# Start-up loads on two DMA queues, PE warm-up matmuls, and a new GpSimd cost model in the static scheduler

A Trainium2 kernel in Tile, reviewed for correctness before it was run.

## The reference

~~~python
import math
import jax, jax.numpy as jnp
from jax import lax
import numpy as np
D_MODEL = 1024
BATCH = 1
SEQ = 512
DEPTH = 2
DEC_BATCH = 1
DEC_SEQ = 64
PAST_LEN = 256
CHUNK = 64
N_PREV_CHUNKS = 8
HEAD_DIM = 64
A_HEADS = 4
REL_CLIP = 128
B_HEADS = 4
B_V_DIM = 2 * HEAD_DIM
C_HEADS = 4
C_Q_LORA = 384
C_KV_LORA = 256
C_NOPE = 64
C_ROPE = 32
C_V = 64
ROPE_THETA = 10000.0
N_MEM = 256
M_HEADS = 4
M_HEAD_DIM = 128
D_FF = 2816
EPS = 1e-6
Q_BLOCK = 128
NEG_INF = -1e30
A_WIDTH = A_HEADS * HEAD_DIM
B_QK_COLS = 4 * B_HEADS * HEAD_DIM
B_WIDTH = B_HEADS * B_V_DIM
C_WIDTH = C_HEADS * C_V
MIX_WIDTH = A_WIDTH + B_WIDTH + C_WIDTH
A_COLS = 3 * A_WIDTH
B_COLS = B_QK_COLS + B_WIDTH
C_COLS = C_Q_LORA + C_KV_LORA + C_ROPE
IN_COLS = A_COLS + B_COLS + C_COLS
M_WIDTH = M_HEADS * M_HEAD_DIM
kernel_name = 'hybrid_streaming_encoder_step'
def rms_norm(x, g):
    xf = x.astype(jnp.float32)
    y = xf * lax.rsqrt(jnp.mean(xf * xf, axis=-1, keepdims=True) + EPS)
    return (y * g.astype(jnp.float32)).astype(x.dtype)
def half_ffn(x, g, w_gate, w_up, w_down):
    h = rms_norm(x, g)
    return 0.5 * ((jax.nn.silu(h @ w_gate) * (h @ w_up)) @ w_down)
def rope(x, pos):
    half = C_ROPE // 2
    inv = ROPE_THETA ** (-jnp.arange(half, dtype=jnp.float32) / half)
    ang = pos.astype(jnp.float32)[:, None] * inv[None, :]
    shape = (ang.shape[0],) + (1,) * (x.ndim - 3) + (half,)
    cos = jnp.cos(ang).reshape(shape)
    sin = jnp.sin(ang).reshape(shape)
    xf = x.astype(jnp.float32)
    x1, x2 = xf[..., :half], xf[..., half:]
    return jnp.concatenate([x1 * cos - x2 * sin, x1 * sin + x2 * cos], axis=-1).astype(x.dtype)
def alibi_slopes(n):
    return jnp.exp2(-8.0 * (jnp.arange(n, dtype=jnp.float32) + 1.0) / n)
def chunk_causal(q_pos, k_pos):
    return (k_pos[None, :] // CHUNK) <= (q_pos[:, None] // CHUNK)
def map_query_blocks(fn, q, q_pos):
    b, s = q.shape[:2]
    nb = s // Q_BLOCK
    qb = jnp.moveaxis(q.reshape((b, nb, Q_BLOCK) + q.shape[2:]), 1, 0)
    pb = q_pos.reshape(nb, Q_BLOCK)
    out = lax.map(lambda a: fn(a[0], a[1]), (qb, pb))
    out = jnp.moveaxis(out, 0, 1)
    return out.reshape((b, s) + out.shape[3:])
def mix_projections(h, pos, p):
    b, t = h.shape[:2]
    u = h @ p['w_in']
    a = u[..., :A_COLS].reshape(b, t, 3, A_HEADS, HEAD_DIM)
    qa = rms_norm(a[:, :, 0], p['a_q_norm'])
    ka = rms_norm(a[:, :, 1], p['a_k_norm'])
    va = a[:, :, 2]
    bqk = u[..., A_COLS:A_COLS + B_QK_COLS].reshape(b, t, 2, B_HEADS, 2, HEAD_DIM)
    qb = rms_norm(bqk[:, :, 0], p['b_q_norm'])
    kb = rms_norm(bqk[:, :, 1], p['b_k_norm'])
    vb = u[..., A_COLS + B_QK_COLS:A_COLS + B_COLS].reshape(b, t, B_HEADS, B_V_DIM)
    c = u[..., A_COLS + B_COLS:]
    c_q = rms_norm(c[..., :C_Q_LORA], p['c_q_lat_norm'])
    c_kv = rms_norm(c[..., C_Q_LORA:C_Q_LORA + C_KV_LORA], p['c_kv_lat_norm'])
    k_pe = rope(c[..., C_Q_LORA + C_KV_LORA:], pos)
    qc = (c_q @ p['c_w_uq']).reshape(b, t, C_HEADS, C_NOPE + C_ROPE)
    qc = jnp.concatenate([qc[..., :C_NOPE], rope(qc[..., C_NOPE:], pos)], axis=-1)
    qc = rms_norm(qc, p['c_q_norm'])
    return qa, ka, va, qb, kb, vb, qc, c_kv, k_pe
def band_attention(q, k, v, q_pos, k_pos, rel_table):
    s = jnp.einsum('bqhd,bkhd->bhqk', q, k).astype(jnp.float32) * (HEAD_DIM ** -0.5)
    rel = jnp.clip(q_pos[:, None] - k_pos[None, :], -REL_CLIP, REL_CLIP) + REL_CLIP
    s = s + rel_table.astype(jnp.float32)[:, rel]
    qc = q_pos[:, None] // CHUNK
    kc = k_pos[None, :] // CHUNK
    vis = (k_pos[None, :] >= 0) & (kc <= qc) & (kc >= qc - N_PREV_CHUNKS)
    prob = jax.nn.softmax(jnp.where(vis, s, NEG_INF), axis=-1)
    return jnp.einsum('bhqk,bkhd->bqhd', prob.astype(v.dtype), v)
def band_attention_prompt(q, k, v, rel_table):
    b, s = q.shape[:2]
    nc = s // CHUNK
    reach = N_PREV_CHUNKS * CHUNK
    band = reach + CHUNK
    pad = ((0, 0), (reach, 0), (0, 0), (0, 0))
    kp = jnp.pad(k, pad)
    vp = jnp.pad(v, pad)
    idx = jnp.arange(nc)[:, None] * CHUNK + jnp.arange(band)[None, :]
    kb = kp[:, idx]
    vb = vp[:, idx]
    qb = q.reshape(b, nc, CHUNK, A_HEADS, HEAD_DIM)
    q_pos = jnp.arange(s).reshape(nc, CHUNK)
    k_pos = idx - reach
    out = jax.vmap(band_attention, in_axes=(1, 1, 1, 0, 0, None), out_axes=1)(qb, kb, vb, q_pos, k_pos, rel_table)
    return out.reshape(b, s, A_HEADS, HEAD_DIM)
def diff_lambda(b_lambda, lam_init):
    lf = b_lambda.astype(jnp.float32)
    return jnp.exp(jnp.sum(lf[0] * lf[1])) - jnp.exp(jnp.sum(lf[2] * lf[3])) + lam_init
def diff_attention(q, k, v, q_pos, k_pos, lam):
    s = jnp.einsum('bqhjd,bkhjd->bjhqk', q, k).astype(jnp.float32) * (HEAD_DIM ** -0.5)
    dist = jnp.abs(q_pos[:, None] - k_pos[None, :]).astype(jnp.float32)
    s = s - alibi_slopes(B_HEADS)[:, None, None] * dist
    s = jnp.where(chunk_causal(q_pos, k_pos), s, NEG_INF)
    prob = jax.nn.softmax(s, axis=-1)
    a = prob[:, 0] - lam * prob[:, 1]
    return jnp.einsum('bhqk,bkhe->bqhe', a.astype(v.dtype), v)
def mla_keys(c_kv, k_pe, w_ukv, k_norm):
    b, t = c_kv.shape[:2]
    kv = (c_kv @ w_ukv).reshape(b, t, C_HEADS, C_NOPE + C_V)
    k = jnp.concatenate([kv[..., :C_NOPE], jnp.broadcast_to(k_pe[:, :, None, :], (b, t, C_HEADS, C_ROPE))], axis=-1)
    return rms_norm(k, k_norm), kv[..., C_NOPE:]
def latent_attention(q, k, v, q_pos, k_pos):
    s = jnp.einsum('bqhd,bkhd->bhqk', q, k).astype(jnp.float32) * ((C_NOPE + C_ROPE) ** -0.5)
    prob = jax.nn.softmax(jnp.where(chunk_causal(q_pos, k_pos), s, NEG_INF), axis=-1)
    return jnp.einsum('bhqk,bkhd->bqhd', prob.astype(v.dtype), v)
def merge_heads(oa, ob, oc, b_sub_norm, w_out, lam_init):
    b, t = oa.shape[:2]
    ob = rms_norm(ob, b_sub_norm) * (1.0 - lam_init)
    o = jnp.concatenate([oa.reshape(b, t, A_WIDTH), ob.reshape(b, t, B_WIDTH), oc.reshape(b, t, C_WIDTH)], axis=-1)
    return o @ w_out
def memory_kv(mem, p):
    b, m = mem.shape[:2]
    mn = rms_norm(mem, p['mem_norm_m'])
    k = rms_norm((mn @ p['mem_w_k']).reshape(b, m, M_HEADS, M_HEAD_DIM), p['mem_k_norm'])
    v = (mn @ p['mem_w_v']).reshape(b, m, M_HEADS, M_HEAD_DIM)
    return k, v
def memory_attention(x, k, v, p):
    b, t = x.shape[:2]
    q = (rms_norm(x, p['mem_norm_x']) @ p['mem_w_q']).reshape(b, t, M_HEADS, M_HEAD_DIM)
    q = rms_norm(q, p['mem_q_norm'])
    s = jnp.einsum('bqhd,bmhd->bhqm', q, k).astype(jnp.float32) * (M_HEAD_DIM ** -0.5)
    prob = jax.nn.softmax(s, axis=-1)
    o = jnp.einsum('bhqm,bmhd->bqhd', prob.astype(v.dtype), v)
    return o.reshape(b, t, M_WIDTH) @ p['mem_w_o']
def prompt_layer(x, mem, p, lam_init):
    s = x.shape[1]
    pos = jnp.arange(s)
    x = x + half_ffn(x, p['ffn1_norm'], p['ffn1_w_gate'], p['ffn1_w_up'], p['ffn1_w_down'])
    h = rms_norm(x, p['mix_norm'])
    qa, ka, va, qb, kb, vb, qc, c_kv, k_pe = mix_projections(h, pos, p)
    oa = band_attention_prompt(qa, ka, va, p['a_rel_bias'])
    lam = diff_lambda(p['b_lambda'], lam_init)
    ob = map_query_blocks(lambda qq, qp: diff_attention(qq, kb, vb, qp, pos, lam), qb, pos)
    kc, vc = mla_keys(c_kv, k_pe, p['c_w_ukv'], p['c_k_norm'])
    oc = map_query_blocks(lambda qq, qp: latent_attention(qq, kc, vc, qp, pos), qc, pos)
    x = x + merge_heads(oa, ob, oc, p['b_sub_norm'], p['w_out'], lam_init)
    mk, mv = memory_kv(mem, p)
    x = x + memory_attention(x, mk, mv, p)
    x = x + half_ffn(x, p['ffn2_norm'], p['ffn2_w_gate'], p['ffn2_w_up'], p['ffn2_w_down'])
    reach = min(N_PREV_CHUNKS * CHUNK, s)
    return x, (ka[:, s - reach:], va[:, s - reach:], kb, vb, c_kv, k_pe, mk, mv)
def sample_layer(x, p, lam_init, ca_k, ca_v, cb_k, cb_v, cc_kv, cc_kpe, cm_k, cm_v):
    n = x.shape[1]
    past = cb_k.shape[1]
    a_len = ca_k.shape[1]
    pos = past + jnp.arange(n)
    x = x + half_ffn(x, p['ffn1_norm'], p['ffn1_w_gate'], p['ffn1_w_up'], p['ffn1_w_down'])
    h = rms_norm(x, p['mix_norm'])
    qa, ka, va, qb, kb, vb, qc, c_kv, k_pe = mix_projections(h, pos, p)
    a_pos = jnp.concatenate([past - a_len + jnp.arange(a_len), pos])
    oa = band_attention(qa, jnp.concatenate([ca_k, ka], axis=1), jnp.concatenate([ca_v, va], axis=1), pos, a_pos, p['a_rel_bias'])
    k_pos = jnp.arange(past + n)
    lam = diff_lambda(p['b_lambda'], lam_init)
    ob = diff_attention(qb, jnp.concatenate([cb_k, kb], axis=1), jnp.concatenate([cb_v, vb], axis=1), pos, k_pos, lam)
    kc, vc = mla_keys(jnp.concatenate([cc_kv, c_kv], axis=1), jnp.concatenate([cc_kpe, k_pe], axis=1), p['c_w_ukv'], p['c_k_norm'])
    oc = latent_attention(qc, kc, vc, pos, k_pos)
    x = x + merge_heads(oa, ob, oc, p['b_sub_norm'], p['w_out'], lam_init)
    x = x + memory_attention(x, cm_k, cm_v, p)
    x = x + half_ffn(x, p['ffn2_norm'], p['ffn2_w_gate'], p['ffn2_w_up'], p['ffn2_w_down'])
    return x, (ka, va, kb, vb, c_kv, k_pe)
def setup_inputs(seed: int = 0) -> dict:
    key = jax.random.key(seed)
    keys = jax.random.split(key, 64)
    counter = [0]
    def nrm(shape, scale=1.0):
        k = keys[counter[0]]
        counter[0] += 1
        return scale * jax.random.normal(k, shape, jnp.float32)
    def gain(n):
        return 1.0 + nrm((DEPTH, n), 0.02)
    def mat(fan_in, fan_out):
        return nrm((DEPTH, fan_in, fan_out), fan_in ** -0.5)
    a_len = min(N_PREV_CHUNKS * CHUNK, PAST_LEN)
    return {
        'x_prompt': nrm((BATCH, SEQ, D_MODEL)),
        'x_sample': nrm((DEC_BATCH, DEC_SEQ, D_MODEL)),
        'mem_prompt': nrm((BATCH, N_MEM, D_MODEL)),
        'cache_a_k': nrm((DEPTH, DEC_BATCH, a_len, A_HEADS, HEAD_DIM)),
        'cache_a_v': nrm((DEPTH, DEC_BATCH, a_len, A_HEADS, HEAD_DIM)),
        'cache_b_k': nrm((DEPTH, DEC_BATCH, PAST_LEN, B_HEADS, 2, HEAD_DIM)),
        'cache_b_v': nrm((DEPTH, DEC_BATCH, PAST_LEN, B_HEADS, B_V_DIM)),
        'cache_c_kv': nrm((DEPTH, DEC_BATCH, PAST_LEN, C_KV_LORA)),
        'cache_c_kpe': nrm((DEPTH, DEC_BATCH, PAST_LEN, C_ROPE)),
        'cache_mem_k': nrm((DEPTH, DEC_BATCH, N_MEM, M_HEADS, M_HEAD_DIM)),
        'cache_mem_v': nrm((DEPTH, DEC_BATCH, N_MEM, M_HEADS, M_HEAD_DIM)),
        'ffn1_norm': gain(D_MODEL),
        'ffn1_w_gate': mat(D_MODEL, D_FF),
        'ffn1_w_up': mat(D_MODEL, D_FF),
        'ffn1_w_down': mat(D_FF, D_MODEL),
        'mix_norm': gain(D_MODEL),
        'w_in': mat(D_MODEL, IN_COLS),
        'a_q_norm': gain(HEAD_DIM),
        'a_k_norm': gain(HEAD_DIM),
        'a_rel_bias': nrm((DEPTH, A_HEADS, 2 * REL_CLIP + 1), 0.1),
        'b_q_norm': gain(HEAD_DIM),
        'b_k_norm': gain(HEAD_DIM),
        'b_lambda': nrm((DEPTH, 4, HEAD_DIM), 0.1),
        'b_sub_norm': gain(B_V_DIM),
        'c_q_lat_norm': gain(C_Q_LORA),
        'c_kv_lat_norm': gain(C_KV_LORA),
        'c_w_uq': mat(C_Q_LORA, C_HEADS * (C_NOPE + C_ROPE)),
        'c_w_ukv': mat(C_KV_LORA, C_HEADS * (C_NOPE + C_V)),
        'c_q_norm': gain(C_NOPE + C_ROPE),
        'c_k_norm': gain(C_NOPE + C_ROPE),
        'w_out': mat(MIX_WIDTH, D_MODEL),
        'mem_norm_x': gain(D_MODEL),
        'mem_w_q': mat(D_MODEL, M_WIDTH),
        'mem_q_norm': gain(M_HEAD_DIM),
        'mem_norm_m': gain(D_MODEL),
        'mem_w_k': mat(D_MODEL, M_WIDTH),
        'mem_w_v': mat(D_MODEL, M_WIDTH),
        'mem_k_norm': gain(M_HEAD_DIM),
        'mem_w_o': mat(M_WIDTH, D_MODEL),
        'ffn2_norm': gain(D_MODEL),
        'ffn2_w_gate': mat(D_MODEL, D_FF),
        'ffn2_w_up': mat(D_MODEL, D_FF),
        'ffn2_w_down': mat(D_FF, D_MODEL),
    }
def reference(x_prompt, x_sample, mem_prompt, cache_a_k, cache_a_v, cache_b_k, cache_b_v,
              cache_c_kv, cache_c_kpe, cache_mem_k, cache_mem_v,
              ffn1_norm, ffn1_w_gate, ffn1_w_up, ffn1_w_down, mix_norm, w_in,
              a_q_norm, a_k_norm, a_rel_bias, b_q_norm, b_k_norm, b_lambda, b_sub_norm,
              c_q_lat_norm, c_kv_lat_norm, c_w_uq, c_w_ukv, c_q_norm, c_k_norm, w_out,
              mem_norm_x, mem_w_q, mem_q_norm, mem_norm_m, mem_w_k, mem_w_v, mem_k_norm, mem_w_o,
              ffn2_norm, ffn2_w_gate, ffn2_w_up, ffn2_w_down):
    xp, xs = x_prompt, x_sample
    prompt_states = [[] for _ in range(8)]
    sample_states = [[] for _ in range(6)]
    for l in range(DEPTH):
        p = {
            'ffn1_norm': ffn1_norm[l], 'ffn1_w_gate': ffn1_w_gate[l], 'ffn1_w_up': ffn1_w_up[l],
            'ffn1_w_down': ffn1_w_down[l], 'mix_norm': mix_norm[l], 'w_in': w_in[l],
            'a_q_norm': a_q_norm[l], 'a_k_norm': a_k_norm[l], 'a_rel_bias': a_rel_bias[l],
            'b_q_norm': b_q_norm[l], 'b_k_norm': b_k_norm[l], 'b_lambda': b_lambda[l],
            'b_sub_norm': b_sub_norm[l], 'c_q_lat_norm': c_q_lat_norm[l],
            'c_kv_lat_norm': c_kv_lat_norm[l], 'c_w_uq': c_w_uq[l], 'c_w_ukv': c_w_ukv[l],
            'c_q_norm': c_q_norm[l], 'c_k_norm': c_k_norm[l], 'w_out': w_out[l],
            'mem_norm_x': mem_norm_x[l], 'mem_w_q': mem_w_q[l], 'mem_q_norm': mem_q_norm[l],
            'mem_norm_m': mem_norm_m[l], 'mem_w_k': mem_w_k[l], 'mem_w_v': mem_w_v[l],
            'mem_k_norm': mem_k_norm[l], 'mem_w_o': mem_w_o[l],
            'ffn2_norm': ffn2_norm[l], 'ffn2_w_gate': ffn2_w_gate[l], 'ffn2_w_up': ffn2_w_up[l],
            'ffn2_w_down': ffn2_w_down[l],
        }
        lam_init = 0.8 - 0.6 * math.exp(-0.3 * l)
        xp, sp = prompt_layer(xp, mem_prompt, p, lam_init)
        xs, ss = sample_layer(xs, p, lam_init, cache_a_k[l], cache_a_v[l], cache_b_k[l], cache_b_v[l],
                              cache_c_kv[l], cache_c_kpe[l], cache_mem_k[l], cache_mem_v[l])
        for lst, arr in zip(prompt_states, sp):
            lst.append(arr)
        for lst, arr in zip(sample_states, ss):
            lst.append(arr)
    pak, pav, pbk, pbv, pckv, pckpe, pmk, pmv = [jnp.stack(s) for s in prompt_states]
    sak, sav, sbk, sbv, sckv, sckpe = [jnp.stack(s) for s in sample_states]
    return (xp, xs, pak, pav, pbk, pbv, pckv, pckpe, pmk, pmv, sak, sav, sbk, sbv, sckv, sckpe)
_drawn_inputs = setup_inputs
def setup_inputs(seed=0):
    import zlib
    import numpy as np
    out = dict(_drawn_inputs(seed))
    spreads = {}
    factors = {'ffn1_norm': 4.296,
     'a_q_norm': 8.0,
     'a_k_norm': 3.004,
     'a_rel_bias': 8.0,
     'b_q_norm': 4.702,
     'b_sub_norm': 4.129,
     'c_q_lat_norm': 8.0,
     'c_kv_lat_norm': 2.768,
     'c_q_norm': 8.0,
     'c_k_norm': 8.0,
     'mem_norm_x': 8.0,
     'mem_q_norm': 8.0,
     'mem_norm_m': 2.86,
     'mem_k_norm': 2.906,
     'ffn2_norm': 5.56,
     'cache_a_k': 8.0,
     'cache_a_v': 8.0}
    for name, (base, spread) in spreads.items():
        noise = np.random.default_rng([zlib.crc32(name.encode()), seed]).standard_normal(out[name].shape)
        drawn = base * np.exp(spread * noise) if base else spread * noise
        out[name] = __import__('jax').numpy.asarray(drawn.astype(out[name].dtype))
    for name, factor in factors.items():
        out[name] = (out[name] * factor).astype(out[name].dtype)
    return out
~~~

## The kernel before

This version passed the check below.

Parts that the change does not touch are left out, as marked.

~~~python
import heapq
import math
from contextlib import ExitStack
import numpy as np
import concourse.bass as bass
import concourse.tile as tile
from concourse import mybir
F32 = mybir.dt.float32
F32R = mybir.dt.float32r
AF = mybir.ActivationFunctionType
ALU = mybir.AluOpType
AX = mybir.AxisListType
D = 1024
DEPTH = 2
SP = 512
SS = 64
T = SP + SS
PAST = 256
NK = D // 128
DFF = 2816
NMEM = 256
HALVES = ((0, 288), (288, 288))
FFN_CHUNKS = ((0, 2), (2, 2), (4, 2), (6, 2), (8, 3))
GROUPS = 6
A_COLS = 768
C0 = 768 + 1536
KPE0 = C0 + 384 + 256
BIG = 1e30
EPS = 1e-6
LN_EXP = "natural_log_exp_and_others"
SILU = "silu_and_others"
GAINS = {}
# ... lines 33 to 41 left out
GCOLS = _n
# ... lines 43 to 58 left out
PLAIN = 4
FFN_STEPS = ffn_steps()
# ... lines 61 to 118 left out
OUT_ORDER = [6, 7, 0, 1, 2, 3, 4, 5]
PLAN = weight_plan()
UNIT_BLOCKS = [cols if ks is None else [(k, c) for c in cols for k in ks] for _, _, ks, cols in PLAN]
UNIT_COLS = [sum(len(c) for _, c in blocks) for blocks in UNIT_BLOCKS]
UNIT_OFF = np.concatenate([[0], np.cumsum(UNIT_COLS)]) * 128
HOPS = {
    ("ACT", "ACT"): 153, ("ACT", "DVE"): 142, ("ACT", "PE"): 265, ("ACT", "POOL"): 200,
    ("DVE", "ACT"): 125, ("DVE", "DVE"): 127, ("DVE", "PE"): 260, ("DVE", "POOL"): 160,
    ("PE", "ACT"): 197, ("PE", "DVE"): 197, ("PE", "PE"): 0,
    ("POOL", "ACT"): 80, ("POOL", "DVE"): 80, ("POOL", "POOL"): 100, ("POOL", "PE"): 250,
}
ENGINES = ("PE", "ACT", "DVE", "POOL", "SP")
class Tile:
    def __init__(self, tag, shape, dtype, name):
        self.tag, self.shape, self.dtype, self.name = tag, tuple(shape), dtype, name
        self.accesses = []
        self.left = 0
        self.last = 0.0
        self.real = None
    def view(self):
        dims, st = [], 1
        for n in reversed(self.shape[1:]):
            dims.insert(0, (n, st))
            st *= n
        return View(self, (0, self.shape[0]), 0, dims, self.dtype, ())
class View:
    def __init__(self, tile, part, off, dims, dtype, path):
        self.tile, self.part, self.off, self.dims, self.dtype, self.path = tile, part, off, dims, dtype, path
    @property
    def shape(self):
        return (self.part[1] - self.part[0],) + tuple(n for n, _ in self.dims)
    def size(self):
        n = 1
        for d, _ in self.dims:
# ... lines 153 to 188 left out
class Program:
    def __init__(self):
        self.ops = []
        self.pos = 0.0
        self.shift = 0.0
        self.tiles = []
        self.free_reach = ("wcd", "xbh", "xbl")
        self.shared = True
        self.extra = {"DVE": 300.0}
        self.quota = {"wcd": 3}
        self.reach = {"s": (-12000.0, 3000.0), "b": (-4000.0, 4000.0)}
    def tile(self, tag, shape, dtype, name):
        t = Tile(tag, shape, dtype, name)
        self.tiles.append(t)
        return t.view()
    def op(self, costs, calls, outs, ins, extra=0.0, dma=False):
        o = Op()
        o.dma = dma
        sb = 0 if dma else sum(1 for v in ins if isinstance(v, View) and v.tile.tag != "sm" and v.size() > 1)
        o.port = [e for e in costs if sb >= {"DVE": 2, "POOL": 1}.get(e, 99)]
        o.calls, o.costs, o.extra, o.prio = calls, costs, extra, self.pos + self.shift
        deps, tiles = {}, {}
        for write, views in ((False, ins), (True, outs)):
            for v in views:
                if not isinstance(v, View):
# ... lines 214 to 216 left out
                for w, x, c in t.accesses:
                    if x is not o and (w or write) and c[0] < b[1] and b[0] < c[1] and c[2] < b[3] and b[2] < c[3]:
                        deps[id(x)] = (x, deps.get(id(x), (0, False))[1] or (w and not write))
                if write:
                    t.accesses = [(w, x, c) for w, x, c in t.accesses
# ... lines 222 to 229 left out
        for x, _ in o.deps:
            x.users.append(o)
        o.done = False
        self.ops.append(o)
        if "PE" in costs:
            self.pos += costs["PE"]
    def order(self, slots, window=60000.0, depth=24):
# ... lines 237 to 277 left out
        while len(out) < len(self.ops):
# ... lines 279 to 290 left out
                        continue
                    seen.append(item)
                    if item[0] > limit:
                        break
                    t = estimate(o, e)
                    if t is None:
                        continue
                    if len(o.costs) > 1:
                        mine = t + o.costs[e] + self.extra.get(e, 0.0)
                        if any(e2 != e and estimate(o, e2) + o.costs[e2] + self.extra.get(e2, 0.0) < mine for e2 in o.costs):
                            continue
                    if pick is None or t < pick[0] - 1.0:
                        pick = (t, o)
                        if t <= free[e] + 1.0:
                            break
                for item in seen:
                    heapq.heappush(h, item)
                if pick is not None and (best is None or pick[0] < best[0]):
                    best = (*pick, e)
            if best is None:
                names = {}
                for t in self.tiles:
                    if id(t) in place and t.left:
                        names.setdefault(t.tag, {}).setdefault(t.name, 0)
                        names[t.tag][t.name] += 1
                raise RuntimeError(f"no instruction can go on; tiles held: {names}")
            t, o, e = best
            for x in o.tiles:
                if x.tag is not None and id(x) not in place:
                    heapq.heappop(avail[x.tag])
                    held[x.name] = held.get(x.name, 0) + 1
                if id(x) not in place:
                    place[id(x)] = True
            end = t + o.costs[e]
            free[e] = end
            if e in o.port:
                port = end
            o.ends = (e, end)
            o.done = True
            out.append((o, e))
            if o.dma:
                dma = max(end + 650.0, dma) + o.extra
                late = 1900.0 if e == "SP" else 3900.0
                o.extra = dma + late - end
                end = dma + late
            for x in o.tiles:
                x.last = max(x.last, end)
                x.left -= 1
                if not x.left and x.tag is not None:
                    heapq.heappush(avail[x.tag], x.last)
                    held[x.name] -= 1
            for u in o.users:
                u.wait -= 1
                if not u.wait:
                    push(u)
        self.total = max(free.values())
        return out
    def issue(self, order, nc, make):
        eng = {"PE": nc.tensor, "ACT": nc.scalar, "DVE": nc.vector, "POOL": nc.gpsimd, "SP": nc.sync}
        def real(v):
            if not isinstance(v, View):
                return v
            if v.tile.real is None:
                v.tile.real = make(v.tile)
            return v.real()
        for o, e in order:
            for fn, k in o.calls[e] if isinstance(o.calls, dict) else o.calls:
                getattr(eng[e], fn)(**{n: real(v) for n, v in k.items()})
def in_psum(v):
    return v.tile.tag == "sm"
def act_cost(src, extra=0):
    return (51 if in_psum(src) else 94) + 0.833 * src.size() + 92 * extra
def pool_cost(n):
    return 250 + 4.5 * n
def copy_cost(src):
    return 66 + (1.04 if in_psum(src) else 0.52) * src.size()
class Trunk:
    N_S = 47
    N_B = 11
    STAGE = 2
    WB = 8
    def __init__(self, a):
        self.a = a
        self.p = Program()
        self.unit = 0
        self.table = self.p.tile(None, [1, 1], F32, "table")
        self.table_name = None
        self.lastw = None
    def new(self, tag, shape, dt, nm):
        return self.p.tile(tag, shape, dt, nm)
    def const(self, shape, dt, nm):
        return self.p.tile(None, shape, dt, nm)
    def sl(self, dt=F32, nm="s"):
        return self.new("s", [128, T], dt, nm)
    def bl(self, dt=F32R, nm="b"):
        return self.new("b", [128, 1024], dt, nm)
    def tiny(self, nm="t"):
        return self.new("tiny", [128, 4], F32, nm)
    def bank(self, nm="pb"):
        return self.new("sm", [128, 512], F32, nm)
    OPEN = ("P", "Y")
    def mms(self, items, side=1):
        cost, calls, outs, ins = 0.0, [], [], []
        for out, lhsT, rhs, start, stop, tr in items:
            n = rhs.size()
            m = lhsT.size()
            if tr:
                cost += 109
            elif rhs.dtype == F32:
                cost += 2 * max(2 * n / 2.4, 107) + 6
            else:
                cost += max(0.4375 * n + 7, 60 if lhsT is self.lastw else (109 if m > 64 else 60))
            self.lastw = lhsT
            calls.append(("matmul", dict(out=out, lhsT=lhsT, rhs=rhs, start=start, stop=stop,
                                         **({"is_transpose": True} if tr else {}),
                                         **({"skip_group_check": True} if out.tile.name in self.OPEN else {}))))
            outs.append(out)
            ins += [lhsT, rhs]
        self.p.op({"PE": cost / side}, calls, outs, ins)
    def mm(self, out, lhsT, rhs, start=True, stop=True, transpose=False):
        self.mms([(out, lhsT, rhs, start, stop, transpose)])
    def act(self, out, in_, func, scale=1.0, bias=None, accum_out=None):
        k = dict(out=out, in_=in_, func=func)
        if bias is not None:
            k["bias"] = bias
        if accum_out is not None:
            k["accum_out"] = accum_out
        if not (isinstance(scale, float) and scale == 1.0):
            k["scale"] = scale
        c = act_cost(in_, isinstance(scale, View) + (bias is not None) + (accum_out is not None))
        tab = [self.table] if func in (AF.Exp, AF.Ln, AF.Silu) else []
        self.p.op({"ACT": c}, [("activation", k)], [out, accum_out], [in_, scale, bias] + tab)
    def vop(self, engs, rate, fn, outs, ins, **k):
        n = max(x.size() for x in ins if isinstance(x, View))
        costs = {}
        for e in engs.split("|"):
            costs[e] = 65 + rate * n if e == "DVE" else pool_cost(n)
        self.p.op(costs, [(fn, k)], outs, ins)
    def tt(self, out, a, b, op, eng="DVE"):
        self.vop(eng, 1.045, "tensor_tensor", [out], [a, b], out=out, in0=a, in1=b, op=op)
    def stt(self, out, in0, scalar, in1, op0, op1):
        c = 65 + 1.045 * in0.size() + (62 if isinstance(scalar, View) else 0)
        self.p.op({"DVE": c}, [("scalar_tensor_tensor", dict(out=out, in0=in0, scalar=scalar, in1=in1, op0=op0, op1=op1))],
                  [out], [in0, scalar, in1])
    def ts(self, out, in0, scalar, op):
        self.vop("DVE", 0.65, "tensor_scalar", [out], [in0, scalar], out=out, in0=in0, scalar1=scalar, scalar2=None, op0=op)
    def red(self, out, in_, op, negate=False):
        self.vop("DVE", 1.045, "tensor_reduce", [out], [in_], out=out, in_=in_, op=op, axis=AX.X,
                 **({"negate": True} if negate else {}))
    def recip(self, out, in_):
        self.vop("DVE", 6.3, "reciprocal", [out], [in_], out=out, in_=in_)
    def copy(self, out, in_):
        self.p.op({"DVE": copy_cost(in_), "POOL": 120 + 3.34 * in_.size()}, [("tensor_copy", dict(out=out, in_=in_))], [out], [in_])
    def memset(self, out, v, eng="DVE"):
        c = 65 + 0.5 * out.size()
        self.p.op({eng: c}, [("memset", dict(ap=out, constant=v))], [out], [])
    def load(self, out, src):
        self.p.op({"SP": 475.0}, [("dma_start", dict(out=out, in_=src))], [out], [], out.size() * 4 * out.shape[0] / 360.0, True)
    def store(self, dst, src):
        self.p.op({"SP": 475.0}, [("dma_start", dict(out=dst, in_=src))], [], [src], src.size() * 4 * src.shape[0] / 360.0, True)
    def gather(self, out, src):
        self.p.op({"POOL": 1000.0}, [("dma_start", dict(out=out, in_=src, accum_op=ALU.add))], [out], [out],
                  out.size() * 8 * out.shape[0] / 360.0, True)
    def hi(self, hi, src):
        self.p.op({"ACT": act_cost(src), "DVE": copy_cost(src)},
                  {"ACT": [("activation", dict(out=hi, in_=src, func=AF.Copy))],
                   "DVE": [("tensor_copy", dict(out=hi, in_=src))]}, [hi], [src])
    def sq(self, out, src):
        n = src.size()
        tt = [("tensor_tensor", dict(out=out, in0=src, in1=src, op=ALU.mult))]
        self.p.op({"ACT": act_cost(src), "DVE": 65 + 1.045 * n, "POOL": pool_cost(n)},
                  {"ACT": [("activation", dict(out=out, in_=src, func=AF.Square))], "DVE": tt, "POOL": tt}, [out], [src, src])
    def rowscale(self, out, src, s):
        n = src.size()
        self.p.op({"ACT": act_cost(src, 1), "DVE": 130 + 0.52 * n},
                  {"ACT": [("activation", dict(out=out, in_=src, func=AF.Copy, scale=s))],
                   "DVE": [("tensor_scalar", dict(out=out, in0=src, scalar1=s, scalar2=None, op0=ALU.mult))]}, [out], [src, s])
    def split2(self, hi, lo, src, eng="DVE|POOL"):
        self.hi(hi, src)
        self.tt(lo, src, hi, ALU.subtract, eng)
    def use_table(self, name):
        if self.table_name != name:
            self.p.op({"ACT": 1283.0}, [("preload_act_table_set", dict(set_name=name))], [self.table], [])
            self.table_name = name
    LR = slice(0, 288), slice(288, 576)
    AHEAD = 9000.0
    def ahead(self):
        return -self.AHEAD * self.p.pos / (self.p.pos + self.AHEAD) - 900.0
    def unit_source(self):
        u = self.unit
        self.unit += 1
        return self.a["wf"][int(UNIT_OFF[u]):int(UNIT_OFF[u + 1])].rearrange("(p c) -> p c", p=128), UNIT_COLS[u], u
    def fetch(self):
        src, n, u = self.unit_source()
        st = self.new("stage", [128, 1536], F32, "stage")
        step = n if u else n // 2
        for c in range(0, n, step):
            self.p.shift += 5.0 * c
            self.load(st[:, c:c + step], src[:, c:c + step])
            self.p.shift -= 5.0 * c
        return st[:, :n], u, src
    def parts(self, src):
        n = src.size()
        hi, lo = self.new("hi", [128, 512], F32R, "whi"), self.new("lo", [128, 512], F32R, "wlo")
        self.split2(hi[:, :n], lo[:, :n], src, "DVE")
        return hi, lo
    def take(self):
        p = self.p
        keep, p.shift = p.shift, self.ahead()
        st, u, _ = self.fetch()
        n = UNIT_COLS[u]
        hl = [self.parts(st[:, c:min(n, c + 512)]) for c in range(0, n, 512)]
        p.shift = keep
        out = []
        c = 0
# ... lines 506 to 515 left out
    def wino(self, movs, sinks):
        p = self.p
        n = 128 * len(movs)
        def ahead(f, *k, early=0.0):
            keep, p.shift = p.shift, self.ahead() - early
            r = f(*k)
            p.shift = keep
            return r
        def load():
            raw, _, src = self.fetch()
            c31 = self.bl(F32, "wcd")[:, :2 * n]
            self.load(c31, src[:, n:3 * n])
            src, _, _ = self.unit_source()
            self.gather(c31, src)
            return raw, c31
        def sums(raw, c31):
# ... lines 532 to 534 left out
            return c4, c2
        raw, c31 = ahead(load, early=self.EARLY)
        w = {}
        def split(names, src):
# ... lines 539 to 541 left out
        def product(ps, nm, i, first, last):
            hi, lo = w[nm]
            for k, mov in enumerate(movs):
                xhi, xlo = mov[i]
                o = slice(128 * k, 128 * k + 128)
                self.mms([(ps, lhs[:, o], x, first and k == 0 and j == 0, last and k == len(movs) - 1 and j == 2, False)
                          for j, (lhs, x) in enumerate(((hi, xhi), (hi, xlo), (lo, xhi)))])
        both = 2 * n <= 512
# ... lines 550 to 553 left out
        P = self.bank("P")[:, :288]
        product(P, "a11", 0, True, False)
        sinks[0](P)
        if not both:
            split(("a12",), raw[:, :n])
        Q = self.bank("Q")[:, :288]
        product(Q, "a12", 1, True, True)
        sinks[1](Q)
        c4, c2 = ahead(sums, raw, c31)
        if both:
            split(("c4", "c2"), raw[:, :2 * n])
        else:
            split(("c2",), c2)
        product(P, "c2", 4, False, False)
        sinks[2](P)
        if both:
# ... lines 570 to 572 left out
        Y = self.bank("Y")[:, :288]
        product(Y, "c3", 5, True, False)
        if not both:
            split(("c1",), c31[:, n:])
        product(P, "c1", 3, False, False)
        sinks[3](P, Y)
        if not both:
            split(("c4",), c4)
        product(P, "c4", 2, False, True)
        sinks[4](P)
        split(("a22",), raw[:, 2 * n:])
        product(Y, "a22", 6, False, True)
        sinks[5](Y)
    EARLY = 3000.0
    def rows2(self):
        m1, m2, w = self.sl(nm="c1"), self.sl(nm="c2"), self.sl(nm="cw1")
        y = self.sl(nm="cw2")
        L, R = self.LR
        ACT = lambda out: lambda ps: self.act(out, ps, AF.Copy)
# ... lines 592 to 598 left out
    def down2(self, movs, xa, xb):
        L, R = self.LR
        w, v = self.sl(nm="dw1"), self.sl(nm="dw2")
        E = "DVE|POOL"
# ... lines 603 to 612 left out
    WADD = "DVE|POOL"
    def gemm(self, nm, w, mov, halves=HALVES, M=128, hook=None):
        n = len(w)
        def step(ps, k, c0, nn):
            whi, wlo = w[k]
            xhi, xlo = mov[k]
            self.mms([(ps[:M, :nn], lhs, x[:, c0:c0 + nn], k == 0 and i == 0, k == n - 1 and i == 2, False)
                      for i, (lhs, x) in enumerate(((whi, xhi), (whi, xlo), (wlo, xhi)))])
        if hook:
            banks = [self.bank(nm) for _ in halves]
            for k in range(n):
                for ps, (c0, nn) in zip(banks, halves):
                    step(ps, k, c0, nn)
            hook()
        for h, (c0, nn) in enumerate(halves):
            if hook:
                ps = banks[h]
            else:
                ps = self.bank(nm)
                for k in range(n):
                    step(ps, k, c0, nn)
# ... lines 634 to 637 left out
            self.tt(t[:M, c], x, self.rb[:M, c], ALU.mult)
        return t
    def gain(self, name, l, j=0, rows=slice(0, 128)):
        c = l * GCOLS + GAINS[name][0] + j
        return self.gains[rows, c:c + 1]
    def stat(self, rs, sq, ones, inv, pieces, rows, krows):
        parts = sq if isinstance(sq, tuple) else (sq,)
        ones = ones[0 if len(parts) > 1 else 1]
        for c0, n in pieces:
            ps = self.bank("st")
            self.mms([(ps[:rows, :n], ones[:krows, :rows], x[:krows, c0:c0 + n], i == 0, i == len(parts) - 1, False)
                      for i, x in enumerate(parts)])
            self.act(rs[:rows, c0:c0 + n], ps[:rows, :n], AF.Ln, scale=inv, bias=self.eps[:rows, :])
        c0 = pieces[0][0]
        c1 = pieces[-1][0] + pieces[-1][1]
        self.act(rs[:rows, c0:c1], rs[:rows, c0:c1], AF.Exp, scale=-0.5)
    def square(self, t, rows=128, cols=T):
        hi, lo = self.sl(F32R, nm="sqh"), self.sl(F32R, nm="sql")
        f = self.sl(nm="sqf")
        self.act(hi[:rows, :cols], t[:rows, :cols], AF.Square)
        self.sq(f[:rows, :cols], t[:rows, :cols])
        self.tt(lo[:rows, :cols], f[:rows, :cols], hi[:rows, :cols], ALU.subtract, "DVE|POOL")
        return (hi, lo), f
    def hv(self, t):
        return t[:, :T].split(2)
    def setup(self):
        a, c = self.a, self.const
        self.x = [c([128, T], F32, f"x{m}") for m in range(NK)]
        self.gains = c([128, DEPTH * GCOLS], F32, "gains")
        self.ident = c([128, 128], F32, "ident")
        onesf = c([128, 128], F32, "onesf")
        blkf = c([128, 128], F32, "blkf")
        self.ones = (c([128, 128], F32R, "onesr"), onesf)
        self.blk = (c([128, 128], F32R, "blkr"), blkf)
        self.stack2 = c([128, 64], F32, "stack2")
        self.eps = c([128, 1], F32, "eps")
        self.rb = c([128, T], F32, "rb")
        self.rm = c([128, NMEM], F32, "rm")
        self.mlam = c([128, 64], F32, "mlam")
        self.lamt = c([128, 8], F32, "lamt")
        self.ones96 = (c([128, 128], F32R, "ones96"), None)
        self.qbd = [[c([128, 128], F32R, f"qbd{i}{j}") for j in range(2)] for i in range(2)]
        self.use_table(LN_EXP)
        for m in range(NK):
            self.p.shift = 740.0 * m - 1000.0
            self.load(self.x[m], a["x"][m])
            if m == 0:
                self.load(self.gains, a["gains"])
        self.memset(onesf, 1.0)
        self.memset(self.eps, EPS)
        self.p.shift = 100000.0
        for i in range(2):
            for j in range(2):
                self.memset(self.qbd[i][j].bitcast(F32), 0.0, "POOL")
        self.memset(self.ones96[0].bitcast(F32), 1.0, "POOL")
        self.memset(self.ones96[0].bitcast(F32)[32:64], 0.0, "POOL")
        self.load(self.ident, a["ident"])
        self.load(blkf, a["blk"])
        self.load(self.stack2, a["stack2"])
        for r, f in (self.ones, self.blk):
            self.act(r, f, AF.Copy)
        for l in range(DEPTH):
            lam_init = 0.8 - 0.6 * math.exp(-0.3 * l)
            for name, f, j in (("a_q_norm", -0.125, 0), ("b_q_norm", -0.125, 0), ("c_q_norm", -(96 ** -0.5), 0),
                               ("c_q_norm", -(96 ** -0.5), 1), ("mem_q_norm", 128 ** -0.5, 0), ("b_sub_norm", 1.0 - lam_init, 0)):
                g = self.gain(name, l, j)
                self.ts(g, g, float(f), ALU.mult)
        self.p.shift = 0.0
    def combine_x(self, m, norm, l):
        t1, t2 = self.sl(nm="xt"), self.sl(nm="xt")
        self.stt(t1, self.x[m], self.gain(norm, l, m), self.rb, ALU.mult, ALU.mult)
        self.stt(t2, self.x[m + 1], self.gain(norm, l, m + 1), self.rb, ALU.mult, ALU.mult)
        b = self.bl(nm="xbh"), self.bl(nm="xbl")
        self.xc.append(self.combine(t1, t2, [x[:, :576] for x in b], [x[:, 576:864] for x in b], "x"))
    def combine(self, t1, t2, b, q, nm):
        L, R = self.LR
        E = "DVE|POOL"
        t3, t4 = self.sl(nm=nm + "t"), self.sl(nm=nm + "t")
        s = self.sl(F32R, nm=nm + "sh"), self.sl(F32R, nm=nm + "sl")
        r = self.sl(F32R, nm=nm + "rh"), self.sl(F32R, nm=nm + "rl")
        self.split2(*s, t2, E)
        self.tt(t3[:, L], t1[:, R], t2[:, R], ALU.subtract, E)
        self.tt(t1[:, R], t1[:, L], t1[:, R], ALU.subtract, E)
        self.split2(*b, t1, E)
        self.tt(t3[:, R], t3[:, L], t1[:, L], ALU.subtract, E)
        self.split2(*r, t3, E)
        self.tt(t4[:, L], t2[:, L], t3[:, R], ALU.add, E)
        self.split2(*q, t4[:, L], E)
        cut = lambda y, c: (y[0][:, c:c + 288], y[1][:, c:c + 288])
        return [cut(b, 0), cut(s, 0), cut(s, 288), cut(b, 288), cut(r, 288), cut(r, 0), tuple(q)]
    def combine_h(self, t1, t2):
        b = self.sl(F32R, nm="hbh"), self.sl(F32R, nm="hbl")
        q = self.sl(F32R, nm="hq")
        return self.combine(t1, t2, b, [q[:, c] for c in self.LR], "h")
    def finish_x(self, m, norm, l, late=None):
        x = self.x[m]
        if m == 0:
# ... lines 735 to 741 left out
        self.xg[m] = (hi, lo)
        keep = self.p.shift
        self.p.shift += late or self.SQ_LATE
        if m == 0:
            self.act(self.accsq, x, AF.Square)
        else:
            sq = self.sl(nm="sq")
            self.act(sq, x, AF.Square)
            self.tt(self.accsq, self.accsq, sq, ALU.add, "DVE|POOL")
        self.p.shift = keep
    SQ_LATE = 2500.0
    def norm_x(self):
        self.use_table(LN_EXP)
        self.stat(self.rb, self.accsq, self.ones, 1.0 / D, HALVES, 128, 128)
    def ffn(self, l, f, nxt):
        movs, parts, gates = {}, {}, {}
        def gated(t1, t2, eng="DVE|POOL"):
            self.act(t1, t1, AF.Silu)
            self.tt(t2, t1, t2, ALU.mult, eng)
            return t2
        for n, (kind, i) in enumerate(FFN_STEPS):
            if kind == "tile":
                def hook():
                    self.norm_x()
                    self.use_table(SILU)
                t1 = self.scaled(self.gemm("g", self.take()[0], self.xg, hook=None if n else hook), "t1")
                t2 = self.scaled(self.gemm("u", self.take()[0], self.xg), "t2")
# ... lines 769 to 794 left out
    def chain_k(self, l, g, t, gname, ones, dim):
# ... lines 796 to 802 left out
        cs = self.sl(nm="cache")
        self.load(cs[:, :512], self.a["ckv"][l, g])
        self.split2(hi[:, T:T + PAST], lo[:, T:T + PAST], cs[:, 0:256])
        self.split2(vhi[:, 640:896], vlo[:, 640:896], cs[:, 256:512])
        self.data["v", g] = (vhi, vlo)
        self.data["k", g] = (hi, lo)
    def transposes(self, items):
        self.mms([(o, i, self.ident[:i.shape[0], :i.shape[0]], True, True, True) for o, i in items])
    def chain_v(self, l, g, t):
        self.store(self.a["o_v"][l, g], t)
        vhi, vlo = self.data["v", g]
        ps = self.bank("vt")
        self.transposes([(ps[:, b * 128:b * 128 + 128], t[:, b * 128:b * 128 + 128]) for b in range(4)])
        self.split2(vhi[:, 0:512], vlo[:, 0:512], ps, "DVE")
        ps = self.bank("vt2")
        self.transposes([(ps[0:64, 0:128], t[:, 512:576])])
        self.split2(vhi[0:64, 512:640], vlo[0:64, 512:640], ps[0:64, 0:128], "DVE")
# ... lines 820 to 833 left out
    def chain_kpe(self, l, t):
# ... lines 835 to 840 left out
        self.store(self.a["o_kpe"][l], self.kpe[64:96, 0:T])
        self.load(self.kpe[64:96, T:T + PAST], self.a["ckpe"][l])
    LANES = (96, 128)
    def evac_uq(self, l, h, w, mov):
# ... lines 845 to 868 left out
    def chain_cv(self, l, p, parts):
        vhi, vlo = self.bl(nm="cvhi"), self.bl(nm="cvlo")
        t = parts[0][0]
        ps = self.bank("cvt")
        self.transposes([(ps[:, b * 128:b * 128 + 128], t[:, b * 128:b * 128 + 128]) for b in range(4)])
        self.split2(vhi[:, 0:512], vlo[:, 0:512], ps, "DVE")
        t = parts[1][0]
        ps = self.bank("cvt2")
        self.transposes([(ps[0:64, 0:128], t[:, 0:64])]
                        + [(ps[:, 128 + b * 128:256 + b * 128], t[:, 64 + b * 128:192 + b * 128]) for b in range(2)])
# ... lines 879 to 881 left out
    PAIRS = ((0, 0), (0, 1), (1, 0))
    def scores(self, ps, q, k, rows, qc, kc):
        return [(ps, q[a][rows, qc[0]:qc[1]], k[b][rows, kc[0]:kc[1]], i == 0, i == 2, False)
                for i, (a, b) in enumerate(self.PAIRS)]
    def softmax(self, p, ps, rows=128, strip=None):
# ... lines 887 to 897 left out
    def load_strip(self, src, cols, negate):
        t = self.sl(nm="strip")
        self.load(t[:, :cols], src)
        if negate:
            self.act(t[:, :cols], t[:, :cols], AF.Copy, scale=-1.0)
        return t[:, :cols]
    def prompt(self, kind, heads, V, O):
        strips = []
        for _, _, src in heads:
            strip = self.maskc if src is None else self.load_strip(src, SP, kind == "A")
            if kind == "A":
                self.memset(strip[0:64, 448:512], BIG)
            strips.append(strip)
        P, half = [{} for _ in heads], [None] * len(heads)
        for i in range(4):
            nk = 128 * (i + 1)
            jobs = []
            for h, (maps, _, _) in enumerate(heads):
# ... lines 916 to 921 left out
                for j, (q, k, rows) in enumerate(maps):
                    ps = self.bank("S")
                    jobs.append((h, j, ps, self.scores(ps[:, :nk], self.data[q], self.data[k], rows,
                                                       (128 * i, 128 * i + 128), (0, nk))))
            self.mms([x for xs in zip(*(items for _, _, _, items in jobs)) for x in xs], len(jobs))
            for h, j, ps, _ in jobs:
                p = P[h][i]
# ... lines 929 to 936 left out
        for h, (_, orow, _) in enumerate(heads):
            PT, half = {}, None
            for j in range(4):
                n = 512 - 128 * j
                ps = self.bank("T")
                self.transposes([(ps[:, 128 * (i - j):128 * (i - j) + 128], P[h][i][:, 128 * j:128 * j + 128]) for i in range(j, 4)])
                if j in (1, 3):
# ... lines 944 to 947 left out
                self.split2(*PT[j], ps[:, :n], "DVE")
            ps = self.bank("O")
            for j in range(4):
                self.mms([(ps[:, 128 * j:512], vh[a][:, 128 * j:128 * j + 128], PT[j][b], j == 0 and i == 0, j == 3 and i == 2, False)
                          for i, (a, b) in enumerate(self.PAIRS)])
            self.act(O[orow, 0:SP], ps[orow, :], AF.Copy)
    def sample(self, kind, q, k, V, O, strip_src):
        M = 128
# ... lines 956 to 959 left out
        p = self.sl(nm="ps")[:M, :320]
        ps = self.bank("SS")
        if kind == "C":
            z = self.sl(F32R, nm="cqs")
            items = []
            for x in range(2):
                self.memset(z[:, 256 * x + 64:256 * x + 192].bitcast(F32), 0.0, "POOL")
                for j in range(2):
                    r = slice(0, self.LANES[j])
                    self.copy(z[r, 256 * x + 192 * j:256 * x + 192 * j + 64], self.data[q[0], q[1] + j][x][r, 512:576])
            for j in range(2):
                qq = [z[:, 256 * x + 128 * j:256 * x + 128 * j + 128] for x in range(2)]
                items += self.scores(ps[:M, :320], qq, self.data[k[0], k[1] + j], slice(0, self.LANES[j]), (0, 128), (512, 832))
            self.mms([(o, a, b, i == 0, i == 5, t) for i, (o, a, b, _, _, t) in enumerate(items)])
        else:
            qq, kk = self.data[q], self.data[k]
            qs = self.qbd[self.nqbd % 2]
            self.nqbd += 1
            for x in range(2):
                for h in range(2):
                    r = slice(64 * h, 64 * h + 64)
                    self.copy(qs[x][r, 64 * h:64 * h + 64], qq[x][r, 512:576])
            self.mms(self.scores(ps[:M, :320], qs, kk, slice(0, 128), (0, 128), (512, 832)))
        s = self.softmax(p, ps[:M, :320], rows=M, strip=strip)
        self.rowscale(p, p, s[:M, 2:3])
        ps = self.bank("TS")
        rhs = self.mlam if kind == "B" else self.ident[:M, :M]
        self.mms([(ps[:n, b * tn:b * tn + tn], p[:, c:c + n], rhs, True, True, kind != "B")
                  for b, (c, n) in enumerate(((0, 64), (64, 128), (192, 128)))])
        hl = self.sl(F32R, nm="pts")
# ... lines 990 to 993 left out
        vh, pt = self.data[V], (hi, lo)
        ps = self.bank("OS")
        self.mms([(ps[:, :tn], vh[x][:n, 512 + 128 * b:640 + 128 * b], pt[y][:n, b * tn:b * tn + tn],
                   b == 0 and i == 0, b == 2 and i == 2, False)
                  for b, n in enumerate((64, 128, 128)) for i, (x, y) in enumerate(self.PAIRS)])
        if kind == "B":
            self.act(O[:, SP:T], ps[:, :64], AF.Copy)
        else:
            for h in range(2):
                r = slice(64 * h, 64 * h + 64)
                self.act(O[r, SP:T], ps[r, 64 * h:64 * h + 64], AF.Copy)
    def lam(self, l):
        lam_init = 0.8 - 0.6 * math.exp(-0.3 * l)
        t = self.sl(nm="lam")
        self.load(t[:, :256], self.a["b_lambda"][l].partition_broadcast(128))
        d = self.lamt
        for i in range(2):
# ... lines 1011 to 1016 left out
    def mix(self, l):
# ... lines 1018 to 1021 left out
        O = {}
        oT = {}
        R = (slice(0, 64), slice(64, 128))
# ... lines 1025 to 1059 left out
        self.rope = self.sl(nm="rope")
        self.load(self.rope, a["rope"])
        self.maskc = self.sl(nm="maskc")[:, :SP]
        self.load(self.maskc, a["maskc"])
        self.kpe = self.bl(F32, "kpe")
        self.memset(self.kpe[96:128], 0.0, "POOL")
# ... lines 1066 to 1081 left out
        KH = ((0, 512), (512, 320))
# ... lines 1083 to 1118 left out
    def mem_kv(self, l):
        a = self.a
        MH = ((0, NMEM),)
# ... lines 1122 to 1173 left out
    def attend_mem(self, h):
        q, k, v = self.data["mq", h], self.mk[h], self.mv[h]
        full = slice(0, 128)
        P = {}
# ... lines 1178 to 1197 left out
        PT = {}
# ... lines 1199 to 1251 left out
def build(tc, a):
# ... lines 1253 to 1256 left out
    with ExitStack() as ctx:
        pool = lambda n, **k: ctx.enter_context(tc.tile_pool(name=n, bufs=1, **k))
        sb, ps = pool("sb"), pool("ps", space=bass.MemoryType.PSUM)
        def make(v):
            p = ps if v.tag == "sm" else sb
            if v.tag is None:
                return p.tile(list(v.shape), v.dtype, name=v.name)
            return p.tile(list(v.shape), v.dtype, tag=v.tag, bufs=slots[v.tag], name=v.name)
        with tc.manual_schedule():
            t.p.issue(order, tc.nc, make)
OUTS = {
# ... lines 1268 to 1384 left out
def kernel(**inputs):
# ... lines 1386 to 1390 left out
    for k, v in arrays.items():
        a[k] = nc.dram_tensor(k, v.shape, mybir.dt.from_np(v.dtype), kind="ExternalInput").ap()
    for k, s in OUTS.items():
        a[k] = nc.dram_tensor(k, s, F32, kind="ExternalOutput").ap()
# ... lines 1395 to 1399 left out
~~~

## The change

The edit shortens the start of the kernel and rebalances elementwise work. The gains and two of the eight `x` tiles are loaded from the ACT queue, so their issue time runs beside the SP queue. Eleven matmuls of a ones matrix into a scratch PSUM bank keep TensorE busy while the first weights arrive, and the activation table load comes after the early loads. `pool_cost` becomes `700 + 1.6 * n`, so the list scheduler sends more long elementwise operations to GpSimd, and the DMA completion estimate treats ACT like SP.

~~~diff
--- before.py
+++ after.py
@@ -329,9 +329,9 @@
             o.done = True
             out.append((o, e))
             if o.dma:
                 dma = max(end + 650.0, dma) + o.extra
-                late = 1900.0 if e == "SP" else 3900.0
+                late = 3900.0 if e == "POOL" else 1900.0
                 o.extra = dma + late - end
                 end = dma + late
             for x in o.tiles:
                 x.last = max(x.last, end)
@@ -360,9 +360,9 @@
     return v.tile.tag == "sm"
 def act_cost(src, extra=0):
     return (51 if in_psum(src) else 94) + 0.833 * src.size() + 92 * extra
 def pool_cost(n):
-    return 250 + 4.5 * n
+    return 700 + 1.6 * n
 def copy_cost(src):
     return 66 + (1.04 if in_psum(src) else 0.52) * src.size()
 class Trunk:
     N_S = 47
@@ -443,10 +443,10 @@
         self.p.op({"DVE": copy_cost(in_), "POOL": 120 + 3.34 * in_.size()}, [("tensor_copy", dict(out=out, in_=in_))], [out], [in_])
     def memset(self, out, v, eng="DVE"):
         c = 65 + 0.5 * out.size()
         self.p.op({eng: c}, [("memset", dict(ap=out, constant=v))], [out], [])
-    def load(self, out, src):
-        self.p.op({"SP": 475.0}, [("dma_start", dict(out=out, in_=src))], [out], [], out.size() * 4 * out.shape[0] / 360.0, True)
+    def load(self, out, src, eng="SP"):
+        self.p.op({eng: 475.0}, [("dma_start", dict(out=out, in_=src))], [out], [], out.size() * 4 * out.shape[0] / 360.0, True)
     def store(self, dst, src):
         self.p.op({"SP": 475.0}, [("dma_start", dict(out=dst, in_=src))], [], [src], src.size() * 4 * src.shape[0] / 360.0, True)
     def gather(self, out, src):
         self.p.op({"POOL": 1000.0}, [("dma_start", dict(out=out, in_=src, accum_op=ALU.add))], [out], [out],
@@ -676,16 +676,19 @@
         self.mlam = c([128, 64], F32, "mlam")
         self.lamt = c([128, 8], F32, "lamt")
         self.ones96 = (c([128, 128], F32R, "ones96"), None)
         self.qbd = [[c([128, 128], F32R, f"qbd{i}{j}") for j in range(2)] for i in range(2)]
-        self.use_table(LN_EXP)
         for m in range(NK):
             self.p.shift = 740.0 * m - 1000.0
-            self.load(self.x[m], a["x"][m])
             if m == 0:
-                self.load(self.gains, a["gains"])
+                self.load(self.gains, a["gains"], "ACT")
+            self.load(self.x[m], a["x"][m], "ACT" if m in (1, 3) else "SP")
+        self.p.shift = -2000.0
         self.memset(onesf, 1.0)
         self.memset(self.eps, EPS)
+        idle = self.bank("idle")
+        self.mms([(idle[:, :128], onesf, onesf, True, True, False) for _ in range(11)])
+        self.use_table(LN_EXP)
         self.p.shift = 100000.0
         for i in range(2):
             for j in range(2):
                 self.memset(self.qbd[i][j].bitcast(F32), 0.0, "POOL")
~~~

## The check

The check is the build for the chip, then a run in the instruction-level simulator with its race detector on. The run must end, and the outputs must be finite and agree with the reference within bounds. The ways it can end:

A. it passes
B. a data race: two accesses to the same memory (SBUF, PSUM or DRAM) that nothing orders, a PSUM bank conflict among them
C. a semaphore race: a wait that different increments can meet, or an increment or clear that is not ordered with a wait and can change what the wait sees
D. deadlock or hang: instructions wait on each other for ever, whether the build finds the cycle, the simulator stops, or the run times out
E. NaN or inf turns up in an output or on the way
F. wrong values: finite, but they differ from the reference by more than the check allows
G. a read of memory that was never written or still holds another tile's data, or an access out of bounds
H. the build refuses the kernel: no space, an operand or instruction that the hardware rules do not allow, or a check of the builder such as low-precision accumulation
I. the chip stops the program with an error

## The review, before the run

The edit has two kinds of effect: new instructions in `setup`, and a different static order everywhere because costs and priorities moved.

**Order and slots (least trust).** `pool_cost` at n = 576 falls from 2842 to about 1622 ns, while DVE stays near 667 plus the 300 bias. Above n ≈ 155 GpSimd is cheaper in the model than before; below that it is dearer. Many `"DVE|POOL"` choices will flip.
- The list is built by dependency counts (`u.wait -= 1; if not u.wait: push(u)`), so it is a topological order. In-order engines waiting only on earlier entries cannot form a cycle.
- A tile takes a slot only from `avail[x.tag]` and gives it back at `x.left == 0`, so the emitted order respects the slot counts.
- The remaining danger is the scheduler painting itself into a corner and raising `no instruction can go on`. The `reach` limits and the `wcd` quota guard against that and are unchanged. This cannot be closed from the visible lines.

**Priorities.** The warm-up op adds 11 × (2 × 107 + 6) = 2420 to `self.pos`. Later operations shift nearly uniformly. `ahead()` goes from −900 to about −2807 at that point, so the first fetch has priority near −387. The `x` loads keep absolute priorities up to 4180, but they have no dependencies and cannot block.

**GpSimd legality.** GpSimd cannot access PSUM (the Trainium skill, "PSUM — Partial Sum Buffer"). The visible PSUM-source splits pass `"DVE"` explicitly (`chain_v`, `prompt`, `chain_cv`), and `scaled` uses the `tt` default, DVE. `combine`, `square`, `finish_x` and the cache splits read SBUF. No elementwise operation gains a new permitted engine. Some uses in `down2` are hidden, but their engine lists did not change.

**Bank `idle`.**
- It has one writer op and no reader. Each matmul has `start=True, stop=True` on `idle[:, :128]`, 512 bytes of one bank.
- The repeated writes come from one in-order engine. The Trainium skill ("TensorE: Matmul & The Clock Gate") says matmuls complete in program order.
- The slot frees after the op. The next tile in that bank starts its own group with `start=True`, and nothing reads the stale columns.
- `OPEN` does not contain `idle`, but every group closes at once, so a group check has nothing to refuse.

**`onesf`.** It is written by `self.memset(onesf, 1.0)`, which is recorded before `mms`, so the read-after-write dependency exists. Both operands are float32 128×128. `stat` already uses `onesf` as a float32 stationary operand, so the form is legal.

**ACT loads.** `nc.scalar` can issue plain DMAs. `gains`, `x[1]` and `x[3]` are tagless tiles with one slot each, written once before any reader is recorded. The later in-place `ts` on gains is recorded after the load. Completion waits come from the tile framework. The `late` edit keeps 1900 for SP and 3900 for POOL, so only ACT is new. `HOPS` has no SP keys, yet SP loads already feed every engine, so the lookup must tolerate or bypass missing pairs.

**Activation table.** `use_table(LN_EXP)` moves after the loads at priority about 420 and has no input. ACT reaches it long before `x[0]` lands. Ln, Exp and Silu operations still list `self.table` as an input, so they cannot pass it. Copy and Square do not depend on the set.

**Cross-engine hazards.** More GpSimd work means more DVE/GpSimd edges, but these are tracked per tile and get semaphores as before. The accumulate DMA still reads and writes `c31` as recorded (`[out], [out]`), after the plain load.

**Numerics.** The same float32 operations run, some on another engine. Both engines already took such operations in the passing version. The warm-up result reaches no output, and the formulas and matmul groups are unchanged.

Chances: A 87%, B 2%, C 1%, D 4%, E 0.5%, F 1%, G 1%, H 3%, I 0.5%.

Forecast: A.

## The result

The version passed the check. It also gave the right result on a Trainium2 chip.

## Which parts matter

Each of these was run through the same check:

- the change without its part at lines 333 to 333 (from `late = 1900.0 if e == "SP" else 3900.0`) of the kernel before: passed the check
- the change without its part at lines 364 to 364 (from `return 250 + 4.5 * n`) of the kernel before: passed the check

## Why

The version passes because the edit changes when things are issued and which engine runs them. It adds eleven matmuls that nothing reads, and it does not change the recorded dependencies among the operations that were there before. Three places carried the risk.

**The new static order.** In the lines printed, `pool_cost` and `late` feed only the estimates by which `order` picks times and engines.
- With `700 + 1.6 * n`, an operation of 576 columns costs about 1622 ns on GpSimd, where it cost 2842. Choices between DVE and GpSimd may therefore flip.
- An operation that depends on others enters a heap when the last of them has been placed (`u.wait -= 1`, `if not u.wait:`). It takes a slot by `heapq.heappop(avail[x.tag])`, and the slot returns only when `x.left` reaches zero. The emitted list is thus consistent with dependencies and slots whatever the estimates are.
- What estimates could still cause is the build error `no instruction can go on`, when the tiles held block every ready operation. The part runs bear on this. The change without the `pool_cost` line passed, and so did the change without the `late` line. Together with the full version, that makes three cost settings that all reached a complete order and right values.

A cheaper GpSimd could have exposed a split that reads PSUM and permits `"DVE|POOL"`, since GpSimd has no path to PSUM. The visible splits from PSUM are passed `"DVE"`, as in `self.split2(vhi[:, 0:512], vlo[:, 0:512], ps, "DVE")`. Loosening one of them would make the build refuse the kernel once GpSimd was chosen (not run).

**The warm-up matmuls.** `idle = self.bank("idle")` is an ordinary `"sm"` tile with one writer op and no reader.
- All eleven matmuls write `idle[:, :128]` from one engine, each as a closed group with start and stop both `True`. No partial sum stays open when the bank passes to its next owner.
- Their operand is ordered by the recording order. `self.memset(onesf, 1.0)` is recorded first, so `op` finds that write in `t.accesses` and makes the matmuls wait for it.
- Had the matmul line stood above the memset, `op` would have recorded a write after a read instead. The matmuls would then have read `onesf` before it was written (not run).

**The loads on ACT.** `gains`, `x[1]` and `x[3]` are tagless tiles, so no slot is reused under a transfer in flight. Each is loaded before any reader is recorded, and the in-place `self.ts(g, g, float(f), ALU.mult)` on the gains comes later in `setup`. Moving the issue to another queue changes neither the writer nor the readers. The waits are derived from tile accesses, not from the queue. A plain `dma_start` from ACT is a legal form.

The table load is safe for a related reason. Exp, Ln and Silu list `self.table` among their inputs, so none that is recorded after the load can be placed before it. `use_table(LN_EXP)` now stands later in the code, but no Exp, Ln or Silu is recorded between its old place and its new one.

**Numbers.** The formulas, matmul groups and accumulation orders are untouched. The engine choices that may flip are among those the earlier version already permitted.

**Not settled.** No run leaves out the ACT loads or the warm-up, so those two rest on the passing whole and on the code. How many operations really moved to GpSimd is not shown. Whether the kernel became faster is not shown either.

## On a chip

The version gave the right result on a Trainium2 chip, so correctness there is settled for that run; nothing shown says how many runs or inputs it covered. For GpSimd work, the Trainium skill ("GPSIMD Engine Reference") states that consecutive Pool instructions do not order the Q7 cores against each other across partitions. The visible elementwise calls keep source and destination on the same partitions, and a speed gain rests on nothing shown.

## The review in hindsight

The forecast was right. The deciding step was to separate estimates from dependencies: "it is a topological order", with slots taken and returned in that same list. That left the cost edits two ways to fail: an operation sent to an engine that may not run it, which the review checked on the visible lines, and a scheduler dead end, which it left open. The part runs and the full version later closed the dead end for three cost settings.

One step was loose. The review says the table load "moves after the loads at priority about 420". That holds in source order only. `x[1]` has priority 740 − 1000 = −260 and `x[3]` has 2220 − 1000 = 1220, so by priority the table load falls between those two ACT loads. Correctness does not depend on it, since `self.table` is an input of every Exp, Ln and Silu. It is still the kind of order that should be read from the priorities and not from the lines.

## What to carry to other kernels

When an edit touches the cost numbers of a static scheduler, first check whether the emitted order can ever break a dependency or a slot count; then look for a scheduling dead end and for operations that land on an engine that may not run them. Check every operation with a choice of engines against the memory it reads, above all PSUM sources that GpSimd might be given. For added warm-up work, check that its operands are written by an earlier recorded instruction and that its accumulation groups are closed before the bank is reused.
